# A change to a kernel

A Trainium2 kernel in Tile. Each change is traced through the code before it is run; then its result is given, and at the end why.

## The inputs

From the reference program:

~~~python
D_MODEL = 1024
BATCH = 1
SEQ = 1024
DEPTH = 2
GRID_W = 64
CTX_LEN = 256
Q_BLOCK = 128
ROPE_THETA = 10000.0
EPS = 1e-6
N_MOD = 6
MLA_HEADS = 8
MLA_NOPE = 64
MLA_ROPE = 32
MLA_V = 64
MLA_Q_RANK = 384
MLA_KV_RANK = 256
POOL_WINDOWS = (2, 4, 8, 16)
POOL_WIDTH = 512
POOL_GROUP = POOL_WIDTH // len(POOL_WINDOWS)
MIX0_IN = MLA_Q_RANK + MLA_KV_RANK + MLA_ROPE + POOL_WIDTH
MIX0_OUT = MLA_HEADS * MLA_V + POOL_WIDTH
GQA_HEADS = 8
GQA_KV_HEADS = 2
GQA_HEAD_DIM = 128
GQA_GROUP = GQA_HEADS // GQA_KV_HEADS
GQA_Q_W = GQA_HEADS * GQA_HEAD_DIM
GQA_KV_W = GQA_KV_HEADS * GQA_HEAD_DIM
D_FF = 2816
CONV_W = 3
N_EVEN = (DEPTH + 1) // 2
N_ODD = DEPTH // 2
kernel_name = 'hybrid_mla_pool_gqa_convffn_dit'
_drawn_inputs = setup_inputs
def setup_inputs(seed: int = 0) -> dict:
    key = jax.random.key(seed)
    ks = iter(jax.random.split(key, 32))
    D = D_MODEL
    def normal(shape, scale=1.0):
        return jax.random.normal(next(ks), shape, jnp.float32) * scale
    def gain(shape):
        return 1.0 + 0.05 * normal(shape)
    return {
        'x': normal((BATCH, SEQ, D)),
        'c': normal((BATCH, D)),
        'ctx': normal((BATCH, CTX_LEN, D)),
        'c_ctx': normal((D,)),
        'w_mod': normal((DEPTH, D, N_MOD * D), D ** -0.5),
        'b_mod': normal((DEPTH, N_MOD * D), 0.02),
        'mix0_w_in': normal((N_EVEN, D, MIX0_IN), D ** -0.5),
        'mla_g_q': gain((N_EVEN, MLA_Q_RANK)),
        'mla_w_uq': normal((N_EVEN, MLA_Q_RANK, MLA_HEADS * (MLA_NOPE + MLA_ROPE)), MLA_Q_RANK ** -0.5),
        'mla_g_kv': gain((N_EVEN, MLA_KV_RANK)),
        'mla_w_uk': normal((N_EVEN, MLA_KV_RANK, MLA_HEADS * MLA_NOPE), MLA_KV_RANK ** -0.5),
        'mla_w_uv': normal((N_EVEN, MLA_KV_RANK, MLA_HEADS * MLA_V), MLA_KV_RANK ** -0.5),
        'pool_w': normal((N_EVEN, len(POOL_WINDOWS), POOL_GROUP, POOL_GROUP), POOL_GROUP ** -0.5),
        'pool_scale': gain((N_EVEN, POOL_WIDTH)),
        'mix0_w_out': normal((N_EVEN, MIX0_OUT, D), MIX0_OUT ** -0.5),
        'gqa_w_in': normal((N_ODD, D, GQA_Q_W + 2 * GQA_KV_W), D ** -0.5),
        'gqa_g_q': gain((N_ODD, GQA_HEAD_DIM)),
        'gqa_g_k': gain((N_ODD, GQA_HEAD_DIM)),
        'gqa_w_out': normal((N_ODD, GQA_Q_W, D), GQA_Q_W ** -0.5),
        'ffn_w_up': normal((DEPTH, D, 2 * D_FF), D ** -0.5),
        'ffn_conv_w': normal((DEPTH, CONV_W, D_FF), CONV_W ** -0.5),
        'ffn_conv_b': normal((DEPTH, D_FF), 0.02),
        'ffn_w_down': normal((DEPTH, D_FF, D), D_FF ** -0.5),
        'g_final': gain((D,)),
    }
def setup_inputs(seed=0):
    import zlib
    import numpy as np
    out = dict(_drawn_inputs(seed))
    spreads = {}
    factors = {'ctx': 3.414,
     'mla_g_q': 8.0,
     'mla_g_kv': 5.288,
     'gqa_g_q': 8.0,
     'gqa_g_k': 8.0,
     'ffn_conv_b': 5.111}
    for name, (base, spread) in spreads.items():
        noise = np.random.default_rng([zlib.crc32(name.encode()), seed]).standard_normal(out[name].shape)
        drawn = base * np.exp(spread * noise) if base else spread * noise
        out[name] = __import__('jax').numpy.asarray(drawn.astype(out[name].dtype))
    for name, factor in factors.items():
        out[name] = (out[name] * factor).astype(out[name].dtype)
    return out
~~~

## The kernel

This version passes the check below. Parts that the changes do not touch are left out, as marked.

~~~python
import numpy as np
import concourse.bass as bass
import concourse.tile as tile
from concourse import mybir
F32 = mybir.dt.float32
F32R = mybir.dt.float32r
BF16 = mybir.dt.bfloat16
AF = mybir.ActivationFunctionType
ALU = mybir.AluOpType
AX = mybir.AxisListType
PSUM = bass.MemoryType.PSUM
D = 1024
NLAT = 1024
NCTX = 256
T = NLAT + NCTX
# ... lines 16 to 21 left out
LATE = 2
# ... lines 23 to 28 left out
def f32(ap):
    return ap.bitcast(F32)
def backbone(tc, a):
    nc = tc.nc
    V, S, P, PE, dma = nc.vector, nc.scalar, nc.gpsimd, nc.tensor, nc.sync
    live = []
    def pool(name, bufs, side, space=None):
# ... lines 36 to 40 left out
        live.append(cm)
# ... lines 42 to 52 left out
    cpool, _ = pool("const", 1, "left")
# ... lines 54 to 60 left out
    mods = [cpool.tile([128, 48, 2], F32, name=f"mod{l}") for l in (0, 1)]
    mod = {(l, w): mods[l][:, :, w] for l in (0, 1) for w in (0, 1)}
# ... lines 63 to 66 left out
    wpool, _ = pool("w", 1, "left")
    def wload(src, n=1024, p=None, tag="w", bufs=2, halves=True):
        p = p or wpool
        raw = wpool.tile([128, 1024], F32, name="raw", tag="raw", bufs=2)
        dma.dma_start(raw[:, :n], src)
        def split(act=False, later=False):
            hi, lo = [p.tile([128, 1024], F32R, name=f"w{z}", tag=tag + z if halves else tag, bufs=bufs) for z in "hl"]
            def low(eng=V):
                eng.tensor_sub(lo[:, :n], raw[:, :n], f32(hi[:, :n]))
                return hi, lo
            if act:
                S.copy(hi[:, :n], raw[:, :n])
            else:
                P.tensor_scalar(out=hi[:, :n], in0=raw[:, :n], scalar1=1.0, scalar2=0.0, op0=ALU.mult, op1=ALU.add)
            return low if later else low()
        return split
    def wsplit(src, n=1024, **kw):
        return wload(src, n, **kw)()
    def wk(w, k, m0=0, m1=128):
        return tuple(x[:, k * 128 + m0 : k * 128 + m1] for x in w)
    class Tmp:
# ... lines 88 to 91 left out
        def __call__(self, tag, n, dt=F32):
# ... lines 93 to 95 left out
            if tag in self.turn:
                p = self.turn[tag].pop(0)
                self.turn[tag].append(p)
# ... lines 99 to 103 left out
    def newton(v, ss, n, width, tmp, dst):
# ... lines 105 to 108 left out
        def rest():
            V.tensor_mul(ln, dst, dst)
            V.scalar_tensor_tensor(out=v, in0=ln, scalar=-0.5, in1=v, op0=ALU.mult, op1=ALU.mult)
            V.scalar_tensor_tensor(out=dst, in0=v, scalar=1.5, in1=dst, op0=ALU.add, op1=ALU.mult)
        return rest
    def add_squares(xs, n, tmp, eng=None, acc=None):
        for j, x in enumerate(xs):
# ... lines 116 to 123 left out
    def squares(xs, n, tmp, eng=None, acc=None):
# ... lines 125 to 129 left out
    def total(sq, n, psb):
        _, hi, lo = sq
        bank = psb("ss")[:, :n]
        PE.matmul(bank, ones, hi, start=True, stop=False)
        PE.matmul(bank, ones, lo, start=False, stop=True)
        return bank
    def rms_of(sq, n, width, tmp, psb, dst):
        newton(sq[0], total(sq, n, psb), n, width, tmp, dst)()
    def rms(xs, n, width, tmp, psb, dst):
        rms_of(squares(xs, n, tmp), n, width, tmp, psb, dst)
    def norm(xs, n, tmp, psb):
        r = tmp("r", n)
        rms(xs, n, D, tmp, psb, r)
        return r
    def modulate(xs, r, n, m, first, tmp, dsts):
        for k, (x, dst) in enumerate(zip(xs, dsts)):
            for f in modulate1(k, x, r, n, m, first, tmp, dst):
                f()
    def modulate1(k, x, r, n, m, first, tmp, dst, pool=True):
# ... lines 149 to 153 left out
        def scale():
            t.append(tmp("y" if k % 2 == 0 else "z", n))
# ... lines 156 to 171 left out
    rowp, _ = pool("row", 1, "left")
# ... lines 173 to 182 left out
    def load_silc(tile_of):
        sil = []
        for w in (0, 1):
            sil.append(tile_of(f"silc{w}"))
# ... lines 187 to 192 left out
    def mod_cols(l, n, k, whos, wm=None):
        i = n * 8 + k
        wm = wm or mod_load(l, n, k)
        for j, w in enumerate(whos):
# ... lines 197 to 216 left out
        if (mt, c) not in raws:
# ... lines 218 to 222 left out
    def low_of(mts, c):
# ... lines 224 to 226 left out
        else:
            t = [low_tile(F32R).rearrange("p (i n) -> p i n", i=2) for _ in mts]
# ... lines 229 to 233 left out
    def alloc_h(p, c, bufs):
        n = CH[c][1]
        if n == 512:
            return [tuple(p.tile([128, 512], F32R, name="h", tag="h", bufs=bufs) for _ in "hl") for _ in range(8)]
        res = []
        for _ in range(4):
            t = [p.tile([128, 2, 256], F32R, name="h", tag="h", bufs=bufs) for _ in "hl"]
# ... lines 241 to 243 left out
    def psb(name="b"):
        return ps.tile([128, 512], F32, name=name, tag="b", bufs=8)
    xp, close_xp = pool("xin", 1, "right")
    tmp = Tmp(xp, x=2, y=2, z=2, hi=2, lo=2, r=2, mrow=1)
    xin, H = {}, {}
    win = {}
    order = [4, 5, 6, 7, 8, 9, 3, 2, 1, 0]
    def getw(i, **kw):
        if i < len(order) and order[i] not in win:
            win[order[i]] = wload(a["win0"][order[i]], **kw)
    def split(mt):
        if mt in win and callable(win[mt]):
            win[mt] = win[mt](mt not in (4, 5, 6))
# ... lines 257 to 271 left out
    def mm_part(mt, c):
        b = psb()[:, : CH[c][1]]
        mm3(b, [(wk(win[mt], k), H[c][k]) for k in range(8)])
# ... lines 275 to 277 left out
    def load_x(c):
        c0, n = CH[c]
        xin[c] = []
        for k in range(8):
# ... lines 282 to 287 left out
            if c == 1 and k > 3:
                xin[c].append(hp.tile([128, 512], F32, name="xin", tag="h", bufs=40))
                dma.dma_start(xin[c][k], a["xl"][k, :, c0 : c0 + n])
                continue
# ... lines 292 to 294 left out
            xin[c].append(t)
    def load_mod(n, half):
        res = []
        for k in range(8):
            res.append(hp.tile([128, 512], F32, name="wn", tag="h", bufs=40))
            dma.dma_start(res[-1], a["wmodn"][n, half, k])
        return res
    def mod_rows(ws):
        b = psb("mod")[:2]
# ... lines 304 to 308 left out
    def mod_turn(n, half, t, one):
        b = psb("turn")
        for m in range(4):
            PE.transpose(b[:, 2 * m : 2 * m + 2], t[:, m * 128 : m * 128 + 128], ident[:2, :2])
        i = n * 8 + half * 4
# ... lines 314 to 346 left out
    getw(0)
    getw(1)
# ... lines 349 to 352 left out
    rms_of(sq, 512, D, tmp, psb, r)
# ... lines 354 to 358 left out
    split(4)
    split(5)
    getw(2, p=xp, tag="w", bufs=1)
# ... lines 362 to 365 left out
    def parts(mts, c, ks, banks):
        for k in ks:
            for mt in mts:
                if mt not in banks:
                    banks[mt] = psb()[:, : CH[c][1]]
                mm3(banks[mt], [(wk(win[mt], k), H[c][k])], first=k == 0, last=k == 7)
# ... lines 372 to 378 left out
    split(6)
# ... lines 380 to 382 left out
    ss2 = total(sq2, 256, psb)
# ... lines 384 to 392 left out
    ss1 = total(sq1, 512, psb)
# ... lines 394 to 406 left out
    tp, close_tp = pool("ta", 1, "right")
    tmp = Tmp(tp, x=3, y=2, hi=2, lo=2, r=1)
    edge = tp.tile([128, 4, 16], F32, name="edge")
    dma.dma_start(edge, a["edge"])
    rt = tp.tile([128, 2, NLAT], F32, name="rt")
    dma.dma_start(rt, a["rt"])
    d_qr = tc.dram_tile([4, 128, T], F32, name="d_qr")
    d_kr = tc.dram_tile([2, 32, T], F32, name="d_kr")
    d_po = tc.dram_tile([4, 2, 128, T], F32, name="d_po")
    jobs = [(0, n, k) for n in (2, 3) for k in range(8)]
    ph = tp.tile([128, 512], F32R, name="ph")
    pl = tp.tile([128, 512], F32R, name="pl")
    class LowRank:
# ... lines 420 to 423 left out
        def sum(self):
            self.ss = total(self.sq, self.n, psb)
        def root(self):
            self.r = tmp("r", self.n)
            self.rest = newton(self.sq[0], self.ss, self.n, self.width, tmp, self.r)
        def apply(self):
            self.rest()
            parts = low_of(self.mts, self.c)
            for i, (x, (hi, lo)) in enumerate(zip(self.xs, parts)):
# ... lines 433 to 436 left out
    def rope_eo(e, o, c, dst, rows, keep, eng=P):
        c0, n = CH[c]
        if c < 2:
            cs, sn = rt[:rows, 0, c0 : c0 + n], rt[:rows, 1, c0 : c0 + n]
            res = []
            for x, y, op in ((e, o, ALU.subtract), (o, e, ALU.add)):
# ... lines 443 to 446 left out
                res.append(r)
        else:
            res = [e, o]
        def rest():
            ps = [[t[:rows] for t in tmp.pair(n)] for _ in res]
            for r, (hi, _) in zip(res, ps):
                S.copy(hi, r)
            for i, (r, (hi, lo)) in enumerate(zip(res, ps)):
                V.tensor_sub(lo, r, f32(hi))
                dma.dma_start(dst(i, 0), f32(hi[:keep]))
                dma.dma_start(dst(i, 1), f32(lo[:keep]))
        return rest
    class PoolOut:
# ... lines 460 to 467 left out
        def product(self, c):
            self.b[c] = psb()[:, : CH[c][1]]
            mm3(self.b[c], [(wk((ph, pl), self.g), self.x[c])])
# ... lines 471 to 479 left out
    def qk(j, bank):
        res = []
        for x, (src, k0, nk) in enumerate(((Q, 0, 3), (KV, 3, 2))):
            for c in (2, 0, 1):
                def piece(x=x, src=src, k0=k0, nk=nk, c=c):
                    c0, n = CH[c]
                    b = bank()[:, :n]
                    mm3(b, [(wk(wqk[j], k0 + k), low[src[k], c]) for k in range(nk)])
                    for i in (0, 1):
# ... lines 489 to 493 left out
                        if x == 0 and c == 2:
                            for z, t in enumerate((hi, lo)):
                                dma.dma_start(f32(t[64:80, :]), d_qr[z, h * 16 : h * 16 + 16, :])
                                dma.dma_start(f32(t[80:96, :]), d_qr[2 + z, h * 16 : h * 16 + 16, :])
                res.append(piece)
        return res
    def window(mt):
        prow = prows[mt]
        wd = WINDOWS[mt]
        cur, step = prow, 1
        while step < wd:
            h0 = 1 if step == 1 else step // 2
            nxt = row(1, name="psum")
            if step == 1:
# ... lines 508 to 512 left out
            cur, step = nxt, step * 2
        def rest():
            for s0, n in ((PADL, NLAT), (PADC, NCTX)):
                V.tensor_mul(cur[:, s0 : s0 + 8], cur[:, s0 : s0 + 8], edge[:, mt, 0:8])
                V.tensor_mul(cur[:, s0 + n - 8 : s0 + n], cur[:, s0 + n - 8 : s0 + n], edge[:, mt, 8:16])
                V.scalar_tensor_tensor(
                    out=prow[:, s0 : s0 + n], in0=cur[:, s0 : s0 + n], scalar=1.0 / wd, in1=prow[:, s0 : s0 + n],
                    op0=ALU.mult, op1=ALU.subtract,
                )
        return rest
    def mod_stream(n):
        b = [psb("mod")[:2] for _ in (0, 1)]
        def step(k):
            w = wpool.tile([128, 1024], F32, name="wn", tag="raw", bufs=2)
            dma.dma_start(w, a["wmodg"][n, k])
            for h in (0, 1):
                PE.matmul(b[h], scol[:, k, :], w[:, h * 512 : h * 512 + 512], start=k == 0, stop=k == 7)
# ... lines 530 to 534 left out
        return [lambda k=k: step(k) for k in range(8)] + [end]
    jobs = [(0, 3, k) for k in range(8)]
    loaded = []
    def bg():
        if loaded:
            loaded.pop(0)()
        if jobs:
            j = jobs.pop(0)
            wm = mod_load(*j, tp)
            loaded.append(lambda: mod_cols(*j, (0, 1), wm))
    in_order = tc.manual_schedule(engines=ENGINES)
    in_order.__enter__()
    getw(3)
    split(7)
    getw(4)
# ... lines 550 to 554 left out
    k0.root()
    split(8)
    k1 = LowRank(KV, 256, GKV, 1)
    b = mm_part(7, 2)
    getw(5)
    k0.apply()
    evac(7, 2, b)
    k2.root()
# ... lines 563 to 566 left out
    k1.root()
    evac(7, 1, b)
    praw = wpool.tile([128, 1024], F32, name="raw", tag="raw", bufs=2)
    dma.dma_start(praw[:, :512], a["pw"])
    part(8, 0)
    split(9)
# ... lines 573 to 577 left out
    getw(6)
    q0.sum()
    q2.sum()
    q0.root()
# ... lines 582 to 587 left out
    q2.root()
    q1.sum()
    b2 = mm_part(9, 2)
    split(3)
    q2.apply()
    q1.root()
    getw(7)
# ... lines 595 to 600 left out
    def steps(n=1):
        for _ in range(n):
            stream.pop(0)()
    fs = {}
    def eo(c):
        c0, n = CH[c]
        xs = [low[mt, c] for mt in Q]
        e, o = psb()[:, :n], psb()[:, :n]
# ... lines 609 to 614 left out
    split(2)
# ... lines 616 to 625 left out
    weo = wload(a["weo"], 768)
# ... lines 627 to 634 left out
    getw(8)
# ... lines 636 to 640 left out
    split(1)
# ... lines 642 to 647 left out
    getw(9)
# ... lines 649 to 652 left out
    po[3].product(0)
    po[3].parts(1)
    po[3].product(2)
# ... lines 656 to 659 left out
    split(0)
    po[3].product(1)
# ... lines 662 to 669 left out
    wqk[0] = wload(a["wqk"][0], 640)
# ... lines 671 to 674 left out
    po[2].product(0)
    po[2].parts(1)
    po[2].product(2)
# ... lines 678 to 682 left out
    po[2].product(1)
    evac(0, 2, b)
    wv = wload(a["wuv"])
# ... lines 686 to 696 left out
    heads = [[[kqp.tile([128, T], F32R, name=f"{x}{i}{z}") for z in "hl"] for x in "qk"] for i in range(3)]
    for _, k in heads:
        for z in (0, 1):
            dma.dma_start(f32(k[z][64:96, :]), d_kr[z])
    fill = qk(0, psb)
    fill.pop(0)()
    fill.pop(0)()
    wv = wv(True)
    po[1].product(0)
    po[1].parts(1)
    po[1].product(2)
    po[1].out(0)
    fill.pop(0)()
    po[1].product(1)
# ... lines 711 to 713 left out
    fill.pop(0)()
# ... lines 715 to 717 left out
    fill.pop(0)()
    po[0].product(0)
    po[0].parts(1)
    po[0].product(2)
    po[0].out(0)
    fill.pop(0)()
    po[0].product(1)
# ... lines 725 to 731 left out
    d_al = tc.dram_tile([3, 128, T], F32, name="d_al")
    class Attn:
        def __init__(self, p, psp, half, prob):
            self.p, self.ps, self.half, self.prob = p, psp, half, prob
            self.now, self.exps, self.early, self.units, self.late, self.fill = 0, [], [], [], [], []
        def bank(self, tag="S"):
            return self.ps.tile([128, 512], F32, name=tag, tag=tag, bufs={"S": 4, "T": 3}[tag])
        def slot(self, scores=None):
# ... lines 740 to 744 left out
            if self.exps and self.exps[0][0] < self.now:
                _, n, f = self.exps.pop(0)
                f()
                if n < 512 and self.exps and self.exps[0][0] < self.now and self.exps[0][1] < 512:
                    self.exps.pop(0)[2]()
            for f in todo:
                f()
            first = self.units.pop(0)[1]() if self.units and self.units[0][0]() else None
            if len(self.late) >= LATE or (first is None and self.late):
                self.late.pop(0)()
            if first:
                self.late.append(first)
            if self.fill:
                self.fill.pop(0)()
        def flush(self):
            while self.exps or self.early or self.units or self.late:
                self.slot()
        def stage(self, qat, kh, kl, q0, lat, sc, *weigh):
# ... lines 763 to 768 left out
            for pieces in plan:
                def scores(pieces=pieces):
                    t = self.bank()
                    todo = []
                    for n, (i, kc) in enumerate(pieces):
# ... lines 774 to 779 left out
                        todo.append(lambda r=rows[i], o=o, kc=kc: r.piece(o, kc))
# ... lines 781 to 783 left out
        class Row:
            def __init__(self, at, i, n, scale, neg):
                self.at, self.i, self.n, self.scale, self.neg = at, i, n, scale, neg
                self.parts, self.ready = [], None
                self.mx = at.p.tile([128, 4], F32, name="mx", tag="mx", bufs=8)
                self.sm = at.p.tile([128, 4], F32, name="sm", tag="sm", bufs=8)
                self.p = None
            def piece(self, s, kc):
                mx, n, at = self.mx, self.n, self.at
                j = len(self.parts)
                self.parts.append((s, kc))
# ... lines 795 to 799 left out
                if isinstance(self.neg, float):
# ... lines 801 to 804 left out
                for j, (s, kc) in enumerate(parts):
                    at.exps.append((at.now, s.shape[-1], lambda s=s, kc=kc, j=j: self.exp(s, kc, j)))
            def exp(self, s, kc, j):
                if self.p is None:
                    self.p = self.at.prob()
                o = self.p[:, kc : kc + s.shape[-1]] if self.n > 1 else self.p
                S.activation(o, s, AF.Exp, scale=self.scale, bias=self.mx[:, 3:4], accum_out=self.sm[:, j : j + 1])
                if j == self.n - 1:
                    self.at.early.append(self.normalise)
            def normalise(self):
# ... lines 815 to 819 left out
                self.ready = self.at.now
        def weigh(self, rows, kts, pv, done):
            out = []
            n = len(kts)
            def ready():
                return all(r.ready and r.ready + LAG <= self.now for r in rows)
            for u in range(0, n, 2):
                def first(u=u):
                    tb = self.bank("T")
# ... lines 829 to 832 left out
                    hi, lo = self.half("th"), self.half("tl")
                    S.copy(hi, tb)
                    V.tensor_sub(lo, tb, f32(hi))
                    def second():
                        if u == 0:
                            out.append(self.ps.tile([128, 256], F32, name="pv", tag="pv", bufs=1))
                        for j in (0, 1):
# ... lines 840 to 842 left out
                            for x, (st, mv) in enumerate(ops):
# ... lines 844 to 847 left out
                self.units.append((ready, first))
    def vpart(t, bank):
        t0 = t % 4 * 128
        b = bank()
        mm3(b, [(tuple(x[:, t0 : t0 + 128] for x in low[KV[k], t // 4]), tuple(x[:, k * 512 : k * 512 + 512] for x in wv)) for k in range(2)])
# ... lines 853 to 858 left out
    for t in range(NV):
        vpart(t, psb)
# ... lines 861 to 863 left out
    ring = [row(0, name="p")] + [row(1, name="p") for _ in (0, 1)] + [ap.tile([128, T], F32, name=f"p{i}") for i in (0, 1)]
    def prob():
        ring.append(ring.pop(0))
        return ring[-1][:, :T]
    at = Attn(ap, psS, lambda name: ap.tile([128, 512], F32R, name=name, tag=name, bufs=LATE + 1), prob)
# ... lines 869 to 871 left out
    at.fill += [lambda t=t: vpart(t, lambda: at.bank("T")) for t in range(NV, 10)]
    for h in range(8):
# ... lines 874 to 879 left out
        elif j < 3:
            at.fill += qk(j + 1, lambda: at.bank("T"))
        def pv(t, h=h):
            return (vt[t][:, h, :],)
        def done(q0, last, i=i, j=j):
            def f(out):
# ... lines 886 to 891 left out
                if last and i == 1 and j < 3:
                    dma.dma_start(d_al[j], al[:, :T])
# ... lines 894 to 897 left out
        for q0 in (0, 256, 1024, 512, 768):
            if q0 == 1024:
                at.stage(qat, *ks, q0, False, lambda i: (SC0, -SC0), (8, 9), pv, done(q0, False))
            else:
                at.stage(qat, *ks, q0, True, lambda i: (SC0, -SC0), range(10), pv, done(q0, q0 == 768))
    at.flush()
# ... lines 904 to 908 left out
    xlp, _ = pool("x", 1, "left")
    xl = [xlp.tile([128, NLAT], F32, name=f"x{k}") for k in range(8)]
    keep, close_keep = pool("keep", 1, "right")
    silc = load_silc(lambda name: keep.tile([128, D], F32, name=name, tag="wx", bufs=2))
    xc = keep.tile([128, 2048], F32, name="xc", tag="xc").rearrange("p (k n) -> p k n", k=8)
# ... lines 914 to 922 left out
    def psb(name="b"):
        return ps.tile([128, 512], F32, name=name, tag="b", bufs=8)
    def project(ws, groups, ops, l, first, ks):
        jobs = [(g, mt) for g in range(len(groups)) for mt in range(8)]
        got = {0: first}
        def get(i):
            if i < len(jobs) and i not in got:
                got[i] = wsplit(ws[jobs[i][1]])
        for i, (g, mt) in enumerate(jobs):
            for q, c in enumerate(groups[g]):
                n = CH[c][1]
                b = psb()[:, :n]
# ... lines 935 to 959 left out
    tmp = Tmp(np_, x=3, y=2, z=1, hi=1, lo=1)
    H = {}
    KS = (0, 2, 1, 4, 3, 6, 5, 7)
    class Norm:
# ... lines 964 to 976 left out
        def split(self):
            self.sq = (self.acc,) + tmp.pair(self.n)
            S.copy(self.sq[1], self.acc)
            V.tensor_sub(self.sq[2], self.acc, f32(self.sq[1]))
        def total(self):
            self.ss = total(self.sq, self.n, psb)
        def root(self):
            self.r = tmp("r", self.n)
            self.rest = newton(self.acc, self.ss, self.n, D, tmp, self.r)
# ... lines 986 to 989 left out
        def mods(self, between=(), pool=True, ks=range(8)):
            between = list(between)
            a, b, c = zip(*[self.mod(k, pool) for k in ks])
            if not pool:
                for k in range(len(ks) + 1):
                    for f in (a[k : k + 1] + b[k : k + 1] + (c[k - 1 : k] if k else ())):
                        f()
                return
            plan = [a[0], a[1], b[0], 0, c[0], b[1], a[2], c[1], b[2], a[3], 0, c[2], a[4], 0, b[4], b[3], c[4], c[3], a[5], a[6], 0, b[6], 0, c[6], b[5], c[5], a[7], 0, 0, b[7], c[7]]
            for f in plan:
                if f:
                    f()
                elif between:
                    between.pop(0)()
            for f in between:
                f()
    def normed(l, c, first):
        H[c] = alloc_h(hp, c, HB)
        n = CH[c][1]
        modulate(xs_of(c), norm(xs_of(c), n, tmp, psb), n, mod[l, 1 if c == 2 else 0], first, tmp, H[c])
    for g, mt in project(a["wout0"], ((0, 2), (1,)), A, 0, w0out, (4, 5, 6, 7, 0, 1, 2, 3)):
# ... lines 1011 to 1015 left out
    def ffn(l, chunks, mods, finish):
# ... lines 1017 to 1030 left out
        mods = list(mods)
        for f in range(NF):
# ... lines 1033 to 1038 left out
            def gate(c):
                n = CH[c][1]
                b = psb("g")[:, :n]
                mm3(b, [(wk(W[f, 0], k), H[c][k]) for k in range(8)])
                S.copy(g[:, G0[c] : G0[c] + n], b)
            def upper(c):
                n = CH[c][1]
                us[c] = psb("u")[:, :n]
# ... lines 1047 to 1065 left out
            def product(c, d, c0=None, n=None, b=None):
                if n is None:
                    c0, n = CH[c]
                b = psb("d")[:, :n] if b is None else b
                mm3(b, [(wk(W[e, 2], d), tuple(x[:, c0 : c0 + n] for x in acts[e])) for e in (f - 1, f)])
                def update():
                    x = xc[:, d, :] if c == 2 else xl[d][:, c0 : c0 + n]
                    m = mod[l, 1 if c == 2 else 0]
                    V.scalar_tensor_tensor(out=x, in0=b, scalar=m[:, 40 + d : 41 + d], in1=x, op0=ALU.mult, op1=ALU.add)
                return update
            if f == NF - 1:
                finish(gate, upper, conv, mix, lambda: down(f), product, lambda _, n: fp.tile([128, 1284], F32, name="sq", tag="g", bufs=2)[:, :n])
# ... lines 1078 to 1086 left out
            for _ in range(4):
                if mods:
                    mod_cols(*mods.pop(0))
            if f % 2 == 1:
                for c in chunks:
                    for d in range(8):
                        product(c, d)()
# ... lines 1094 to 1096 left out
    wx = {}
    regions = []
    def finish0(gate, upper, conv, mix, down, product, spare):
        regions.append(tc.manual_schedule(engines=ENGINES))
        regions[-1].__enter__()
        down()
        wx["q0"] = wload(a["win1"][0], p=keep, tag="wx", halves=False)
        gate(0)
        gate(1)
        conv(0)
        upper(0)
        wx["q0"] = wx["q0"]()
        wx["v0"] = wload(a["wv1"][0])
        mix(0)
        upper(1)
        wx["v1"] = wload(a["wv1"][1])
        conv(1)
        mix(1)
        for c in (0, 2, 1):
            norms[c] = Norm(1, c, 0)
        n0, n2, n1 = norms[0], norms[2], norms[1]
        for d in range(8):
            product(0, d)()
            n0.add()
        gate(2)
        upper(2)
        n0.split()
        conv(2)
        wx["v0"] = wx["v0"](True, True)(P)
        ups = [product(1, d) for d in range(3)]
        n0.total()
        mix(2)
        tables("natural_log_exp_and_others", False)
        n0.root()
        ups += [product(1, d) for d in range(3, 8)]
        for f in ups[:4]:
            f()
        wx["v1"] = wx["v1"](True, True)(P)
        n0.rest()
        for d in range(0, 8, 2):
            b = psb("d")
            fs = [product(2, d + i, b=b[:, i * 256 : i * 256 + 256]) for i in (0, 1)]
            ups.append(lambda fs=fs: [f() for f in fs])
        n0.mods(ups[4:])
    mods1 = [(0, 5, k, (0, 1)) for k in range(8)] + [(1, n, k, (0, 1) if n < 2 else (0,)) for n in range(6) for k in range(8)]
    ffn(0, (0, 1, 2), mods1, finish0)
    vp, close_vp = pool("v1", 1, "left")
    v1 = [None] * 10
    def v1_of(t):
        if v1[t] is None:
            v = vp.tile([128, 512], F32R, name=f"v1{t}", tag={4: "hi", 5: "lo", 6: "y", 7: "z"}.get(t, f"v{t}"))
            v1[t] = v[:, :256], v[:, 256:]
        return v1[t]
    rq, nrq = (vp.tile([128, 8, 8], F32, name=n) for n in ("rq", "nrq"))
    tp, close_tp = pool("tb", 1, "right")
    tmp.also(vp, "hi", "lo", "y", "z")
    rc = tp.tile([128, NLAT], F32, name="rc")
    rs = tp.tile([128, NLAT], F32, name="rs")
    dma.dma_start(rc, a["rc"])
    dma.dma_start(rs, a["rs"])
    k1 = [[row(g, F32R, f"k1{g}{h}") for h in "hl"] for g in (0, 1)]
    qtiles = {}
    def q_of(h, c):
        c0, n = CH[c]
        if h in (2, 3):
            if h not in qtiles:
                qtiles[h] = keep.tile([128, NLAT], F32, name="q", tag="wx", bufs=2)
            return qtiles[h][:, c0 : c0 + n]
        if h < 2:
            if 0 not in qtiles:
                qtiles[0] = keep.tile([128, 2048], F32, name="q", tag="xc")
            return qtiles[0][:, c0 + h * 1024 :][:, :n]
        if (h, c) not in qtiles:
            qtiles[h, c] = hp.tile([128, 512], F32, name="q", tag="h", bufs=HB)
        return qtiles[h, c]
    def rope1(b, c, gcol, dst, n):
        c0 = CH[c][0]
        t = tmp("y", n)
        V.scalar_tensor_tensor(out=t, in0=b, scalar=cols[:, gcol : gcol + 1], in1=rc[:, c0 : c0 + n], op0=ALU.mult, op1=ALU.mult)
        for d0 in (0, 64):
            s0 = 64 - d0
            V.scalar_tensor_tensor(
                out=dst[d0 : d0 + 64], in0=b[s0 : s0 + 64], scalar=cols[s0 : s0 + 64, gcol : gcol + 1],
                in1=rs[s0 : s0 + 64, c0 : c0 + n], op0=ALU.mult, op1=ALU.mult,
# ... lines 1181 to 1190 stand in the diff
        mm3(b, [(wk(win[mt], k), H[c][k]) for k in ks], first=ks[0] == 0, last=ks[-1] == 7)
        return b
    class Key:
        def __init__(self, g, c, b):
            self.g, self.c, self.b, self.n = g, c, b, CH[c][1]
            self.sq = squares([b], self.n, tmp)
        def middle(self):
            n = self.n
            ss, self.r = total(self.sq, n, psb), tmp("r", n)
            self.rest = newton(self.sq[0], ss, n, 128, tmp, self.r)
            self.t = tmp("z", n)
            if self.c < 2:
                rope1(self.b, self.c, G1K, self.t, n)
        def end(self):
            c0, n = CH[self.c]
            t = self.t
            self.rest()
            if self.c < 2:
                V.tensor_mul(t, t, self.r)
            else:
                V.scalar_tensor_tensor(out=t, in0=self.b, scalar=cols[:, G1K : G1K + 1], in1=self.r, op0=ALU.mult, op1=ALU.mult)
            hi, lo = (x[:, c0 : c0 + n] for x in k1[self.g])
            S.copy(hi, t)
            V.tensor_sub(lo, t, f32(hi))
    ssq = {}
    class Query:
        def __init__(self, h, c, b):
            self.h, self.c, self.b = h, c, b
            sq, (hi, lo) = tmp("y", 512), tmp.pair(512)
            S.activation(sq, b, AF.Square)
            P.tensor_scalar(out=hi, in0=sq, scalar1=1.0, scalar2=0.0, op0=ALU.mult, op1=ALU.add)
            V.tensor_sub(lo, sq, f32(hi))
            self.sq = hi, lo
        def middle(self):
            h, i = self.h, (self.h // 4, self.c)
            if i not in ssq:
                ssq[i] = psb("ssq")
            st = sel[:, 112 - 16 * h : 240 - 16 * h]
            for z, x in enumerate(self.sq):
# ... lines 1230 to 1239 stand in the diff
        for k in ks:
            for t in ts:
                if t not in banks:
                    banks[t] = bank()[:, :256]
                t0 = t * 128 - CH[c][0]
                mm3(banks[t], [(tuple(x[:, t0 : t0 + 128] for x in H[c][k]), tuple(x[:, (k % 4) * 256 : (k % 4) * 256 + 256] for x in wv[k // 4]))], first=k == 0, last=k == 7)
    def keep_values(ts, banks):
        for t in ts:
            hi, lo = v1_of(t)
# ... lines 1249 to 1255 stand in the diff
        b = bank()
        for i in range(4):
            PE.transpose(b[:, i * 128 : i * 128 + 128], r[:, i * 128 : i * 128 + 128], ident)
        x, y = (t[:, 4 * c : 4 * c + 4, 4 * g : 4 * g + 4] for t in (rq, nrq))
        S.activation(x, b.rearrange("p (i h z) -> p i h z", i=4, z=16)[:, :, 4 * g : 4 * g + 4, 0], AF.Copy, scale=128 ** -0.5)
        P.tensor_scalar(out=y, in0=x, scalar1=-1.0, scalar2=1.0, op0=ALU.mult, op1=ALU.mult)
    def half(name):
        return hp.tile([128, 512], F32R, name=name, tag="h", bufs=HB)
    n0, n2, n1 = norms[0], norms[2], norms[1]
# ... lines 1265 to 1272 stand in the diff
    b = product(0, 0, range(6))
# ... lines 1274 to 1289 stand in the diff
        last, started = started, None
        if last:
            last.middle()
        if pending:
            mt, c, b = pending.pop(0)
# ... lines 1295 to 1365 stand in the diff
    close_n()
    ap, close_ap = pool("att1", 1, "right")
    psS, close_psS = pool("psS1", 1, None, PSUM)
    at = Attn(ap, psS, half, lambda: ap.tile([128, T], F32, name="p", tag="p", bufs=5))
    A = {c: [None] * 8 for c in (0, 1)}
    qs = {}
    def qsplit(h):
        qs[h] = [wpool.tile([128, NLAT], F32R, name=f"q{z}", tag=f"w{z}", bufs=2) for z in "hl"]
        def piece(c):
            hi, lo = (x[:, 512 * c : 512 * c + 512] for x in qs[h])
            P.tensor_scalar(out=hi, in0=q_of(h, c), scalar1=1.0, scalar2=0.0, op0=ALU.mult, op1=ALU.add)
            V.tensor_sub(lo, q_of(h, c), f32(hi))
        return [lambda: piece(0), lambda: piece(1)]
    def vfill(t):
        b = {}
# ... lines 1381 to 1387 stand in the diff
            if q0 == 512:
                if h < 7:
                    at.fill += qsplit(h + 1)
                else:
                    w1out = wsplit(a["wout1"][0])
            def done(out, h=h, c=q0 // 512, o=q0 % 512):
                if A[c][h] is None:
                    A[c][h] = (half("oh"), half("ol"))
                hi, lo = (x[:, o : o + 256] for x in A[c][h])
                t = f32(half("vo")[:, :256])
                S.copy(t, out)
                P.tensor_scalar(out=hi, in0=t, scalar1=1.0, scalar2=0.0, op0=ALU.mult, op1=ALU.add)
                P.tensor_sub(lo, t, f32(hi))
            def pv(t, g=g):
                return tuple(x[:, g * 128 : g * 128 + 128] for x in v1[t])
            def qat(q, h=h):
                if h == 0:
                    return tuple(x[:, q % 512 : q % 512 + 128] for x in q0s[q // 512])
                return tuple(x[:, q : q + 128] for x in qs[h])
            def sc(i, h=h, t=q0 // 128):
                return rq[:, t + i, h : h + 1], nrq[:, t + i, h : h + 1]
            at.stage(qat, *k1[g], q0, True, sc, range(10), pv, done)
    at.flush()
    regions[-1].__exit__(None, None, None)
    close_psS()
    close_ap()
    close_vp()
    close_keep()
    ps, close_ps = pool("pse", 1, None, PSUM)
    def psb(name="b"):
        return ps.tile([128, 512], F32, name=name, tag="b", bufs=8)
    np_, close_n = pool("n2", 1, "right")
    tmp = Tmp(np_, x=2, y=2, z=2, hi=1, lo=1, r=1)
    for g, mt in project(a["wout1"], ((0,), (1,)), A, 1, w1out, range(8)):
        if mt == 7:
            normed(1, g, 3)
    def finish1(gate, upper, conv, mix, down, product, spare):
        regions.append(tc.manual_schedule(engines=ENGINES))
        regions[-1].__enter__()
        down()
        gate(0)
        gate(1)
        conv(0)
        upper(0)
        upper(1)
        mix(0)
        conv(1)
        mix(1)
        tables("natural_log_exp_and_others", False)
        pieces = ((0, 512), (512, 256), (768, 256))
        late = None
        for c0, n in pieces:
            acc = tmp("x", n)
            for d in range(8):
                product(None, d, c0, n)()
                x = xl[d][:, c0 : c0 + n]
                if d == 0:
                    S.activation(acc, x, AF.Square)
                else:
                    sq = tmp("y", n)
                    S.activation(sq, x, AF.Square)
                    (V if d > 5 else P).tensor_add(acc, acc, sq)
                if d == 3 and late:
                    late()
                    late = None
            hi, lo = tmp.pair(n)
            S.copy(hi, acc)
            V.tensor_sub(lo, acc, f32(hi))
            def late(c0=c0, n=n, sq=(acc, hi, lo)):
                r = tmp("r", n)
                newton(sq[0], total(sq, n, psb), n, D, tmp, r)()
                for k in range(8):
                    x = xl[k][:, c0 : c0 + n]
                    V.scalar_tensor_tensor(out=x, in0=x, scalar=cols[:, GFIN + k : GFIN + k + 1], in1=r, op0=ALU.mult, op1=ALU.mult)
                    dma.dma_start(a["y"][k, :, c0 : c0 + n], x)
        late()
        regions[-1].__exit__(None, None, None)
    ffn(1, (0, 1), (), finish1)
    while live:
        live.pop().__exit__(None, None, None)
# ... lines 1468 to 1470 left out
def _columns(v):
    return v.reshape(-1, 128).T
def _rope(dim):
# ... lines 1474 to 1479 left out
    return np.cos(ang).T, np.sin(ang).T
def layout(i):
    i = {k: np.asarray(v) for k, v in i.items()}
    r = {}
    r["xl"] = i["x"][0].T.reshape(8, 128, NLAT)
    r["xc"] = i["ctx"][0].T.reshape(8, 128, NCTX).transpose(1, 0, 2)
# ... lines 1486 to 1506 left out
    r["win1"] = _tiles(w[:, :1280].reshape(D, 10, 128)[:, :, perm].reshape(D, 1280))
    r["wv1"] = w[:, 1280:].reshape(2, 4, 128, 256).transpose(0, 2, 1, 3).reshape(2, 128, 1024)
# ... lines 1509 to 1519 left out
    for g, wd in enumerate(WINDOWS):
# ... lines 1521 to 1546 left out
~~~

## The check

Each version is built for the chip and then run in the instruction-level simulator with its race detector on. The run must end, and the outputs must be finite and agree with the reference within bounds. A version can fail by a data race, a semaphore race, a deadlock, NaN or inf, wrong values, a read of memory that it has not written, or a refusal by the build. The simulator fills memory that was never written with NaN and refuses most reads of bytes that still belong to an earlier tile. Tile gives a tile its slot at its first write; tiles of one tag take their slots in the order in which the code first writes them, while other ready work may be reordered; a deadlock over slots is found when the kernel is built.

## Change 1, to the kernel above

~~~diff
--- before.py
+++ after.py
@@ -1181,10 +1181,16 @@
             )
         P.tensor_add(dst, dst, t)
     win = {0: wx["q0"]}
-    def getw(i):
-        win[i] = wload(a["wv1"][int(i[1])] if isinstance(i, str) else a["win1"][i])
-    def split(i):
+    wnext = [1, 2, 8, 3, 9, "v0", "v1", 4, 5, 6, 7, "V0", "V1"]
+    loads = list(wnext)
+    def getw():
+        if loads:
+            i = loads.pop(0)
+            win[i] = wload(a["wv1"][int(i[1])] if isinstance(i, str) else a["win1"][i])
+    def split():
+        i = wnext.pop(0)
         win[i] = win[i](True, True)(P)
+        getw()
     def product(mt, c, ks=range(8), b=None):
         if b is None:
             b = psb("qk")[:, : CH[c][1]]
@@ -1230,10 +1236,9 @@
                 PE.matmul(ssq[i], st, x, start=h % 4 == 0 and z == 0, stop=h % 4 == 3 and z == 1)
             rope1(self.b, self.c, G1Q, q_of(h, self.c), 512)
         def end(self):
-            if (self.h, self.c) == (3, 1):
-                for c in (0, 1):
-                    r = roots(0, c)
-                    later.append(lambda c=c, r=r: scales(0, c, r, psb))
+            if self.h % 4 == 3 and (self.h, self.c) != (7, 1):
+                r = roots(self.h // 4, self.c)
+                later.append(lambda: scales(self.h // 4, self.c, r, psb))
     wv = wx["v0"], wx["v1"]
     def values(ts, ks, banks, bank=lambda: psb("v")):
         c = ts[0] // 4
@@ -1249,7 +1254,8 @@
             S.copy(hi, banks[t])
             V.tensor_sub(lo, banks[t], f32(hi))
     def roots(g, c):
-        r, v = f32(half("r")), f32(half("v"))
+        r = f32(half("r")) if (g, c) == (1, 1) else tp.tile([128, 512], F32, name="rq", tag="rq")
+        v = tmp("x", 512)
         newton(v, ssq.pop((g, c)), 512, 128, tmp, r)()
         return r
     def scales(g, c, r, bank):
@@ -1265,8 +1271,8 @@
     bv = {}
     pending = []
     values(range(4), KS, bv)
-    getw(8)
-    getw(9)
+    getw()
+    getw()
     for _ in range(8):
         n1.add(V)
     n1.split()
@@ -1274,16 +1280,21 @@
     n1.total()
     product(0, 0, range(6, 8), b)
     pending.append((0, 0, b))
-    split(8)
+    split()
     n1.root()
-    split(9)
+    split()
     keep_values(range(4), bv)
     n1.rest()
-    pending.append((8, 0, product(8, 0)))
+    pending.append((1, 0, product(1, 0)))
     n1.mods([lambda: n2.add(V)] * 8)
     n2.split()
-    pending.append((9, 0, product(9, 0)))
+    pending.append((2, 0, product(2, 0)))
     pending.append((0, 1, product(0, 1, KS)))
+    n2.total()
+    n2.root()
+    pending.append((1, 1, product(1, 1)))
+    n2.rest()
+    n2.mods(pool=False)
     started, later = None, []
     def step():
         nonlocal started
@@ -1295,71 +1306,49 @@
             started = Key(mt - 8, c, b) if mt > 7 else Query(mt, c, b)
         if last:
             last.end()
-    def job(mt, c):
+    jobs = [(2, 1), (8, 2), (3, 0), (8, 0), (8, 1), (3, 1), (9, 2), (9, 0), (9, 1), "v"] + [(h, c) for h in range(4, 8) for c in (0, 1)]
+    free = 1
+    for i, job in enumerate(jobs):
+        if job == "v":
+            bv = {}
+            split()
+            wv = win["v0"], win["v1"]
+            values((8, 9), range(4), bv)
+            split()
+            values((8, 9), range(4, 8), bv)
+            step()
+            keep_values((8, 9), bv)
+            free = 1
+            continue
+        mt, c = job
         b = product(mt, c, range(4))
         if pending:
             step()
+        for _ in range(free):
+            split()
         product(mt, c, range(4, 8), b)
         pending.append((mt, c, b))
         while later:
             later.pop(0)()
         step()
-    n2.total()
-    n2.root()
-    pending.insert(0, pending.pop(1))
-    step()
-    b = product(8, 1, range(4))
-    n2.rest()
-    step()
-    product(8, 1, range(4, 8), b)
-    pending.append((8, 1, b))
-    n2.mods(pool=False)
-    win[1] = wload(a["win1"][1], p=keep, tag="wx", halves=False)
-    job(9, 1)
-    split(1)
-    getw("v0")
-    job(8, 2)
-    job(9, 2)
-    split("v0")
-    getw("v1")
-    job(1, 0)
-    split("v1")
-    getw(2)
-    getw(3)
-    job(1, 1)
-    bv = {}
-    wv = win["v0"], win["v1"]
-    values((8, 9), range(8), bv)
-    step()
-    keep_values((8, 9), bv)
-    split(2)
-    split(3)
-    getw(4)
-    getw(5)
-    after = {3: (4, 6), 4: (5, 7), 5: (6, "v0"), 6: (7, "v1"), 7: ("v0", None)}
-    for h in range(2, 8):
-        job(h, 0)
-        if h in after:
-            i, j = after[h]
-            split(i)
-            if j:
-                getw(j)
-        job(h, 1)
+        free = int(all(x == "v" or x[0] != mt for x in jobs[i + 1 :]))
     while pending:
         step()
     last = started
-    wv = [win["v0"]] * 2
+    split()
+    wv = [win["V0"]] * 2
     q0s = {c: (half("qh"), half("ql")) for c in (0, 1)}
     for c in (0, 1):
         hi, lo = q0s[c]
         S.copy(hi, q_of(0, c))
         V.tensor_sub(lo, q_of(0, c), f32(hi))
-    split("v1")
     values((4, 5), range(4), bv)
     last.middle()
-    wv = [win["v0"], win["v1"]]
+    while later:
+        later.pop(0)()
+    wv = [win["V0"], win["V1"]]
     values((4, 5), range(4, 8), bv)
-    rB = {c: roots(1, c) for c in (0, 1)}
+    rB = roots(1, 1)
     keep_values((4, 5), bv)
     close_ps()
     close_tp()
@@ -1381,7 +1370,7 @@
         values((t,), range(8), b, lambda: at.bank("T"))
         keep_values((t,), b)
     at.fill += [lambda t=t: vfill(t) for t in (6, 7)]
-    at.fill += [lambda c=c: scales(1, c, rB[c], lambda: at.bank("T")) for c in (0, 1)]
+    at.fill += [lambda: scales(1, 1, rB, lambda: at.bank("T"))]
     for h in range(8):
         g = h // 4
         for q0 in (0, 256, 512, 768):
~~~

### Trace

1. The hunks, in order.
 - `getw`/`split`: they lose their argument and follow `wnext`/`loads`. Tags: `raw` (2 slots), `wh`/`wl` (2 each).
 - `Query.end`: it takes roots for (3,0), (3,1) and (7,0), and queues `scales`.
 - `roots`: `r` becomes a new tile, tag `rq`, in `tp` (1 slot, 2 KiB per partition), except for (1,1). `v` moves from `h` to `tmp("x")`.
 - Start: heads 1 and 2 are produced before the keys, and `n2` is finished before any `step()`. PSUM tag `b` has 8 banks.
 - Loop: the `jobs` list replaces the `job` calls; `free` decides the splits. `q_of` uses tags `xc`, `wx` and `h`.
 - Tail: `V0`/`V1`, one `rB`, one fill fewer.

2. Do the splits deliver each weight before its first product? The first two splits give 1 and 2. The loop then runs as follows.
 - (2,1): `free = 1`, split 8.
 - (8,2): split 3. Since 8 and 3 recur, (3,0), (8,0) and (8,1) split nothing.
 - (3,1): split 9, because 8 ended at (8,1).
 - (9,2): split v0. (9,0) and (9,1) split nothing.
 - "v": split v1, then 4 between its two halves.
 - (4,0): 5. (5,0): 6. (6,0): 7. (7,0): V0. After the loop: V1.

 That is 13 splits for 13 names, and each name is split before its product. `"V0"` indexes `a["wv1"][int("0")]`, so the key is legal.

3. Can a `wh`/`wl` slot be taken while its old weight is still needed? The values v0 and v1 fill A and B at first and are last read by `values(range(4), KS, bv)`. Then 1 takes A and 2 takes B.
 - 8 takes A after `product(1, 1)`; 3 takes B after (2,1).
 - 9 takes A after (8,1); v0 takes B after (3,1); v1 takes A after (9,1).
 - 4 takes B after `values((8, 9), range(4), bv)`; 5 takes A after the v1 half.
 - 6 takes B after (4,1); 7 takes A after (5,1); V0 takes B after (6,1); V1 takes A after (7,1).

 Every last reader stands earlier in program order, so no slot waits on a later instruction.

4. Does `raw` with two slots hold? `split` ends with `P.tensor_sub` reading `raw`, and only then calls `getw()`. Two loads are outstanding, one is consumed, one is loaded. `if loads:` stops the last two calls. The load order equals the split order because `loads = list(wnext)`.

5. PSUM: does any point need a ninth bank?
 - Before the loop: four `bv` banks, (0,0) and the sum of `n1` make six. `keep_values(range(4), bv)` frees four.
 - Then (0,0), (1,0), (2,0), (0,1), the sum of `n2` and (1,1) come to at most six.
 - Trip 0: five pending plus (2,1) is six. The second `step` runs Query(0,0).middle and opens ssq(0,0): seven, then six once rope has read the bank.
 - Trip 1: (8,2) makes seven. The middles of (1,0) and (2,0) leave five.
 - Trip 2: (3,0) makes six, ssq(0,1) seven; five at the end.
 - Trip 3: (8,0) makes six. The middle of (2,1) gives five, and Key(8,2)'s sum makes six again.
 - Trip 4: Query(3,0).end consumes ssq(0,0), and `scales` opens one bank.

 Later trips hold few. The peak is seven of eight.

6. Is each ssq bank complete and started before it is read? For c=0 the middles run 0, 1, 2, 3: trips 0 (second step), 1, 1 and 4. For c=1 they run 0 and 1 (trip 2), 2 (trip 3) and 3 (the step of (9,2)). The start flag falls on h=0 or 4, z=0, and `stop` on h=3 or 7. The Trainium skill's PSUM page says `first_mm` clears the bits of its bank and quadrants; each group has its own bank, so interleaving the two groups loses no sum. `ssq.pop` runs in `end`, or for (1,1) in the tail's `rB = roots(1, 1)`, each time after that query's own `middle`.

7. Does the `later` lambda capture the wrong `r`? `r` is local to each `end` call and `self` is the method's, so each lambda keeps its own pair. (0,0) is queued in the first step of trip 4 and drained in that trip. (0,1) is queued in the last step of (9,2) and drained in (9,0). (1,0) is queued in the step of (7,1) and drained after `last.middle()`. Each drain precedes the next `roots`, so the single `rq` slot frees in time. For (1,1), `r` is in `h`, which outlives `close_tp()`; its fill reads it in attention.

8. Does `tmp("x")` for `v` overrun its three slots? At Query(3,0).end, Key(8,0) has started, and its squares may hold one x tile; `v` is the second. Should `newton` take another for `ln` (its first lines are left out), that is a third. `newton(...)()` finishes at once, before Key(8,0).middle. Query(3,1).end beside Key(9,2) is alike, and Query(7,0).end has no Key. The printed counts leave no forced wait.

9. Tag `h`: are slots free for `q_of(4..7)`? H[0], H[1] and H[2] hold 16, 16 and 8 tiles. H[2] ends at `values((8, 9), range(4, 8), bv)`, so eight slots are free before Query(4,0).middle, which runs in trip (4,1). Seven q tiles are written up to Query(7,0). The four `qh`/`ql` tiles come after (7,0), the last reader of H[0], which frees 16 more. q(7,1) and the last `r` follow. At Query(3,0).end H[2] is still live, but `r` and `v` no longer draw on `h`, so nothing waits there.

10. Could `q_of` overwrite live data in `keep`? Heads 0 and 1 take tag `xc`. `n2.mods(pool=False)` now stands before the first `step()`, so the context chunk has been read. Heads 2 and 3 take the two `wx` slots of `win[0]`. Its last reader is `product(0, 1, KS)`, before Query(2,0).middle. Head 1's weight no longer uses `wx`.

11. Norm and key temporaries: `n2`'s pair lives from `n2.split()` to `n2.total()`, with only products between. In `step`, `last.middle()` precedes the next query's squares, so hi/lo alternate safely. The `vp` slots shared with v1[4] and v1[5] are written by `keep_values((4, 5), bv)`, after `last.middle()` read the final hi/lo.

12. Operand legality: `tp.tile([128, 512], F32)` is plain SBUF F32, the dtype that `f32(half("r"))` gave the transpose and the newton ops. No operand reaches GpSimd from PSUM. Growth is 2 KiB per partition in pool "tb"; the pool totals are not printed, so no sum can be formed.

13. Tail: `values` takes wv[0] for k<4 and wv[1] for k≥4; `[win["V0"]] * 2` serves the first half and V1 is in place for the second. The reused `bv` holds keys 8 and 9, so 4 and 5 get fresh banks. Group 1, c=0 scales are written before attention; c=1 is a fill long before h=4. `qsplit(1)` still follows both `vfill` calls, so V0/V1 are released first.

14. Weighing: no step found a fault. The riskiest new access is the one-slot `rq` tile rewritten by successive roots, closed by `while later: later.pop(0)()` ahead of each next `roots`. Next is the bank count, which peaks at seven of eight. What remains is the unprinted SBUF total and the opening lines of `newton`. The forecast is a pass.

Verdict before the run: it passes the check (chance of passing: 83 in 100).

### Result

The version passed the check.

## Why change 1 passed

A near version deadlocked:

~~~text
DeadlockException: Deadlock detected!
Tile v_15821 (needed by I-15822, InstActivation from kernel.py::105) is waiting for a slot of tag 'h' of pool 'h' (bufs=40); all of that tag's slots are held by h_14930, h_14931, h_14932, h_14933, h_14934, h_14935, h_14936, h_14937, h_14938, h_14939, h_14940, h_14941, h_14942, h_14943, h_14944, h_14945, h_15228, h_15229, h_15230, h_15231, h_15232, h_15233, h_15234, h_15235, h_15236, h_15237, h_15238, h_15239, h_15240, h_15241, h_15242, h_15243, h_15393, h_15394, h_15395, h_15396, h_15397, h_15398, h_15399, h_15400.
[cut]
~~~

From that version to this one:

~~~diff
--- before.py
+++ after.py
@@ -1237,8 +1237,7 @@
             rope1(self.b, self.c, G1Q, q_of(h, self.c), 512)
         def end(self):
-            if (self.h, self.c) == (3, 1):
-                for c in (0, 1):
-                    r = roots(0, c)
-                    later.append(lambda c=c, r=r: scales(0, c, r, psb))
+            if self.h % 4 == 3 and (self.h, self.c) != (7, 1):
+                r = roots(self.h // 4, self.c)
+                later.append(lambda: scales(self.h // 4, self.c, r, psb))
     wv = wx["v0"], wx["v1"]
     def values(ts, ks, banks, bank=lambda: psb("v")):
@@ -1256,5 +1255,6 @@
             V.tensor_sub(lo, banks[t], f32(hi))
     def roots(g, c):
-        r, v = f32(half("r")), f32(half("v"))
+        r = f32(half("r")) if (g, c) == (1, 1) else tp.tile([128, 512], F32, name="rq", tag="rq")
+        v = tmp("x", 512)
         newton(v, ssq.pop((g, c)), 512, 128, tmp, r)()
         return r
@@ -1345,7 +1345,9 @@
     values((4, 5), range(4), bv)
     last.middle()
+    while later:
+        later.pop(0)()
     wv = [win["V0"], win["V1"]]
     values((4, 5), range(4, 8), bv)
-    rB = {c: roots(1, c) for c in (0, 1)}
+    rB = roots(1, 1)
     keep_values((4, 5), bv)
     close_ps()
@@ -1369,5 +1371,5 @@
         keep_values((t,), b)
     at.fill += [lambda t=t: vfill(t) for t in (6, 7)]
-    at.fill += [lambda c=c: scales(1, c, rB[c], lambda: at.bank("T")) for c in (0, 1)]
+    at.fill += [lambda: scales(1, 1, rB, lambda: at.bank("T"))]
     for h in range(8):
         g = h // 4
~~~

In the new `jobs` order heads 2 and 3 finish before the `"v"` block. H[2] is still needed there: `values((8, 9), range(4), bv)` and the second half read it last. At Query(3,0).end and Query(3,1).end all 40 slots of tag `h` are held by H[0], H[1] and H[2], 16 + 16 + 8 tiles.

What keeps this right is `r = ... tp.tile([128, 512], F32, name="rq", tag="rq")` with `v = tmp("x", 512)`: neither takes an `h` slot there.

The near version still had `f32(half("v"))`. Its message names tile v of tag `h`, bufs=40, and lists 40 holders, all named h, in blocks of 16, 16 and 8, and none named q. That fits Query(3,1).end, in the step of (9,2). The cycle is likely this: the Activation waits for a slot; `scales` in trip (9,0) has PE transposes that need its result; the reads that free H[2] stand after them in the ordered region.

The rule comes from the message: when all of a tag's slots are held, a tile waits until a holder of its tag is released. In the kernel before change 1, `values((8, 9), range(8), bv)` ran before `job(2, 0)`, so H[2] was free in time.

With one `rq` slot, `roots` now runs per chunk, and `while later` drains each scale before the next. The near version is a build-time deadlock, so no program reaches a chip.

The trace in hindsight. The forecast was right. Step 9 decided it: it counted 16, 16 and 8 tiles and saw that H[2] is still live at Query(3,0).end while `r` and `v` no longer use `h`. The near version's message lists those same 40 holders. Step 14 ranks `rq` as riskiest, while the near run shows the `h` slots to be the place that broke; step 9 had already closed it. Steps 8 and 11 rest on left-out lines of `Tmp` and `newton`, and step 12 left the space sum open; the pass settles these for the check.

To carry over. When a reordering moves a step earlier than the last read of tiles that fill a tag, count the tag's holders at that step and check whether any new tile it writes draws on the same tag.
